# A change to a kernel

A Trainium2 kernel in Tile for eight cores. Each change is traced through the code before it is run; then its result is given, and at the end why.

## The inputs

From the reference program:

~~~python
D_MODEL = 2048
BATCH = 1
SEQ = 256
DEPTH = 1
HEAD_DIM = 128
A_HEADS = 8
DIL_PATTERNS = ((128, 1), (512, 4), (2048, 16))
B_Q_HEADS = 8
B_KV_HEADS = 2
GRID_W = 64
ROPE_THETA = 10000.0
Q_BLOCK = 128
NORM_EPS = 1e-6
PEER_HEADS = 8
PEER_N_KEYS = 128
PEER_N_EXPERTS = PEER_N_KEYS * PEER_N_KEYS
PEER_QUERY_DIM = 256
PEER_TOPK = 16
TOKEN_BLOCK = 128
A_WIDTH = A_HEADS * HEAD_DIM
B_Q_WIDTH = B_Q_HEADS * HEAD_DIM
B_KV_WIDTH = B_KV_HEADS * HEAD_DIM
MIX_WIDTH = A_WIDTH + B_Q_WIDTH
IN_COLS = 3 * A_WIDTH + B_Q_WIDTH + 2 * B_KV_WIDTH
kernel_name = "hybrid_dilated_gqa_peer_encoder"
_drawn_inputs = setup_float32
def setup_float32(seed: int = 0) -> dict:
    key = jax.random.key(0)
    ks = jax.random.split(key, 12)
    f32 = jnp.float32
    x = jax.random.normal(ks[0], (BATCH, SEQ, D_MODEL), f32)
    norm1_g = 1.0 + 0.02 * jax.random.normal(ks[1], (DEPTH, D_MODEL), f32)
    w_in = jax.random.normal(ks[2], (DEPTH, D_MODEL, IN_COLS), f32) * D_MODEL ** -0.5
    q_norm_g = 1.0 + 0.02 * jax.random.normal(ks[3], (DEPTH, HEAD_DIM), f32)
    k_norm_g = 1.0 + 0.02 * jax.random.normal(ks[4], (DEPTH, HEAD_DIM), f32)
    w_out = jax.random.normal(ks[5], (DEPTH, MIX_WIDTH, D_MODEL), f32) * MIX_WIDTH ** -0.5
    norm2_g = 1.0 + 0.02 * jax.random.normal(ks[6], (DEPTH, D_MODEL), f32)
    peer_w_query = jax.random.normal(ks[7], (DEPTH, D_MODEL, PEER_HEADS * PEER_QUERY_DIM), f32) * D_MODEL ** -0.5
    peer_sub_keys = jax.random.normal(ks[8], (DEPTH, PEER_HEADS, 2, PEER_N_KEYS, PEER_QUERY_DIM // 2), f32) * (PEER_QUERY_DIM // 2) ** -0.5
    peer_u = jax.random.normal(ks[9], (DEPTH, PEER_N_EXPERTS, D_MODEL), f32) * D_MODEL ** -0.5
    peer_v = jax.random.normal(ks[10], (DEPTH, PEER_N_EXPERTS, D_MODEL), f32) * PEER_HEADS ** -0.5
    final_norm_g = 1.0 + 0.02 * jax.random.normal(ks[11], (D_MODEL,), f32)
    return {"x": x, "norm1_g": norm1_g, "w_in": w_in, "q_norm_g": q_norm_g,
            "k_norm_g": k_norm_g, "w_out": w_out, "norm2_g": norm2_g,
            "peer_w_query": peer_w_query, "peer_sub_keys": peer_sub_keys,
            "peer_u": peer_u, "peer_v": peer_v, "final_norm_g": final_norm_g}
def setup_float32(seed=0):
    import zlib
    import numpy as np
    out = dict(_drawn_inputs(seed))
    spreads = {}
    factors = {'norm1_g': 3.409,
     'q_norm_g': 7.441,
     'k_norm_g': 8.0,
     'final_norm_g': 8.462,
     'norm2_g': 7.006}
    for name, (base, spread) in spreads.items():
        noise = np.random.default_rng([zlib.crc32(name.encode()), seed]).standard_normal(out[name].shape)
        drawn = base * np.exp(spread * noise) if base else spread * noise
        out[name] = __import__('jax').numpy.asarray(drawn.astype(out[name].dtype))
    for name, factor in factors.items():
        out[name] = (out[name] * factor).astype(out[name].dtype)
    return out
def setup_inputs():
    return {k: jnp.asarray(v).astype(jnp.bfloat16) for k, v in setup_float32(0).items()}
~~~

## The kernel

This version passes the check below. Parts that the changes do not touch are left out, as marked.

~~~python
import math
import ml_dtypes
import numpy as np
import concourse.bass as bass
from concourse import mybir
BF = mybir.dt.bfloat16
F32 = mybir.dt.float32
I32 = mybir.dt.int32
U32 = mybir.dt.uint32
FR = mybir.dt.float32r
A = mybir.AluOpType
AF = mybir.ActivationFunctionType
AX = mybir.AxisListType
G = [list(range(8))]
KB = 1024
EPS = 1e-6
SC = 128 ** -0.5
def input_shard_spec():
    return {
        "peer_u": (None, ("core_a", "core_b", "hbm"), None),
        "peer_v": (None, ("core_a", "core_b", "hbm"), None),
    }
def _consts():
    i = np.arange(128)
    ident = np.eye(128)
    iota = np.tile(i[None, :], (128, 1))
# ... lines 27 to 40 left out
    bias = np.stack([lm - 2.0 ** -(h + 1.0) * d for h in range(8)])
    bhi = bias.astype(ml_dtypes.bfloat16)
    bias = np.concatenate([bhi, (bias - bhi.astype(np.float64)).astype(ml_dtypes.bfloat16)], axis=2)
# ... lines 44 to 47 left out
    codes = np.tile(np.array(codes, dtype=np.int32)[None, :], (128, 1))
    return cb, rope, np.ascontiguousarray(bias), np.ascontiguousarray(codes)
SEG = ((0, 1, 16), (1, 2, 8), (2, 4, 5), (4, 8, 3), (8, 16, 1))
MAN = {mybir.EngineType.PE, mybir.EngineType.DVE, mybir.EngineType.Activation}
NC = sum((b - a) * n for a, b, n in SEG)
def exchange(tc, out, in_, stream=None, **kw):
    with tc.collective(replica_groups=G, shared_outs=[out], sems=1, stream=stream) as cc:
        (r,) = cc.sems
        n = cc.remote_dma_broadcast_einops(out, in_, remote_sem=r, **kw)
        cc.wait_inc(r, n, acquire=[out])
def kernel(tc, ins, outs):
# ... lines 59 to 66 left out
    with tc.sbuf_pool(name="big", bufs=1) as big, tc.sbuf_pool(name="sm", bufs=1) as sm, tc.psum_pool(name="ps", bufs=8) as pp:
        def ps(shape=(128, 512), dt=F32):
            return pp.tile(list(shape), dt, name="ps", tag="ps")
        def at(kb, shape, dt, name):
            return big.tile(list(shape), dt, name=name, offset=int(kb * KB))
        def st(shape, dt, name):
            return sm.tile(list(shape), dt, name=name)
        UT = [at(4 * i, [128, 8, 128, 2], BF, f"ut{i}") for i in range(16)]
# ... lines 75 to 94 left out
        bias = at(26, [128, 2, 384], BF, "bias")
# ... lines 96 to 103 left out
        def dep(x, y, sync=True):
            c = mybir.DependencyClass.Sync if sync else mybir.DependencyClass.NoSync
            tc.add_manual_dep(x.ins, y.ins.name, mybir.DependencyInfo(c, mybir.DependencyReason.DATA), reason="order")
# ... lines 107 to 116 left out
        def load_w(w, c0):
            for h in range(4):
                nc.sync.dma_start(out=w[:, 4 * h:4 * h + 4], in_=wi[:, 4 * h:4 * h + 4, bass.ds(pid * 128 + c0, 128)])
# ... lines 120 to 126 left out
        def load_late(g):
            def wva_(h):
                dep(nc.sync.dma_start(out=wva[:, 4 * h:4 * h + 4], in_=wi[:, 4 * h:4 * h + 4, bass.ds(pid * 128 + 2048, 128)]), g)
            dep(nc.sync.dma_start(out=bias[:], in_=bias_d[bass.ds(pid, 1)].rearrange("a p (h c) -> (a p) h c", h=2)), g)
            for h in (0, 2, 1, 3):
                wva_(h)
            wov = ins["w_out"][0].rearrange("(a R p) c -> p a R c", a=2, R=8)
            for a in (0, 1):
                for h in range(2):
                    dep(nc.sync.dma_start(out=wo[:, a, 4 * h:4 * h + 4], in_=wov[:, a, 4 * h:4 * h + 4, bass.ds(pid * 256, 256)]), g)
        def load_wq(qs, g):
            wqv = ins["peer_w_query"][0].rearrange("(R q i j) c -> R q i j c", R=8, q=8, i=16)
            for q in qs:
                d = nc.sync.dma_start(out=wq[:, q], in_=wqv[:, q, :, :, bass.ds(pid * 256, 256)])
                if g is not None:
                    dep(d, g)
        def load_skn(g):
            dep(nc.sync.dma_start(out=skn[:], in_=ins["peer_sub_keys"][0, bass.ds(pid, 1)].rearrange("a c n d -> n (a c) d")), g)
        def load_cb(g):
            dep(nc.sync.dma_start(out=cb[:, 1:7], in_=cbv[:, 1:7]), g)
            dep(nc.sync.dma_start(out=codes[:], in_=codes_d[:]), g)
        def load_u(i, gate=None):
            u = at(64 + 4 * i, [128, 4, 512], BF, f"u{i}")
            ul = ins["peer_u"][0, 128 * i:128 * i + 128].rearrange("(c el) (a f) -> el a c f", el=32, a=4)
            for a in range(4):
                d = nc.sync.dma_start(out=u[32 * a:32 * a + 32], in_=ul[:, a])
                if gate is not None:
                    dep(d, gate)
            return u
        def trans_u(i, u):
            uu = u[:].rearrange("p c f -> p (c f)").bitcast(U32).rearrange("p (c b q i) -> p q c b i", c=4, b=2, q=8)
            nc.vector.transpose(out=UT[i][:].rearrange("p q e j -> p (q e j)").bitcast(U32).rearrange("p (q c e) -> p q c e", q=8, c=4), in_=uu)
        us = []
# ... lines 160 to 173 left out
        def warm(n, src=None):
            p = ps()
            for _ in range(n):
                if src is None:
                    nc.tensor.matmul(p[:], lhsT=wz[:, 0:128], rhs=wz[:], start=True, stop=True)
                else:
                    nc.tensor.matmul(p[:, 0:256], lhsT=wzs[:], rhs=src, start=True, stop=True)
        rops = {}
        def rstd_of(ms, name, w=2, eps=True):
            if eps:
                m = st([ms.shape[0], w], F32, name + "m")
                nc.gpsimd.tensor_scalar(out=m[:], in0=ms, scalar1=EPS, scalar2=None, op0=A.add)
                ms = m[:]
            r = st([ms.shape[0], w], F32, name)
            rops[name] = nc.gpsimd.tensor_tensor(out=r[:], in0=ms, in1=nhalf[0:ms.shape[0], 0:w], op=A.pow)
            return r
        def diag(col, name):
            dg = at(24, [128, 2, 128], F32, name + "d") if name == "r1b" else st([128, 2, 128], F32, name + "d")
            for t in range(2):
                nc.vector.tensor_scalar(out=dg[:, t], in0=idf[:], scalar1=col[:, t:t + 1], scalar2=None, op0=A.mult)
            return dg
        def rowcast(col, name, dg):
            p = ps() if name == "r1b" else pr2
            nc.tensor.matmul(p[:, 0:256], lhsT=ones[:], rhs=dg[:].rearrange("p t n -> p (t n)"), start=True, stop=True)
            r = at(42, [128, 256], F32, name) if name == "r1b" else st([128, 256], F32, name)
            nc.scalar.copy(out=r[:], in_=p[:, 0:256])
            return r
# ... lines 201 to 204 left out
        dm = st([128, 4], F32, "dm")
        pkq = ps((128, 2, 192))
        def conv(dst, src, h):
            nc.vector.tensor_copy(out=dst[:, 4 * h:4 * h + 4], in_=src[:, 4 * h:4 * h + 4])
        with tc.manual_schedule(engines=MAN):
# ... lines 210 to 232 left out
            for h in range(4):
                conv(wkq[:, :, 64:192], wqb, h)
                for k in range(4 * h, 4 * h + 4):
                    for t in range(2):
                        nc.tensor.matmul(pkq[:, t], lhsT=xf[:, k, 128 * t:128 * t + 128], rhs=wkq[:, k], start=k == 0 and t == 0, stop=k == 15, skip_group_check=True)
            for t in range(2):
                nc.scalar.activation(out=(sqj if t else sqk)[:], in_=xt[t][:], func=AF.Square, scale=2048 ** -0.5, accum_out=ss1[:, t:t + 1])
            nc.scalar.copy(out=kvs[:], in_=pkq[:, :, 0:64])
            r1 = rstd_of(ss1[:], "r1")
        for t in range(2):
            nc.gpsimd.tensor_copy(out=xs[:, t], in_=xt[t][:, bass.ds(pid * 256, 256)])
        exchange(tc, kvr[:], kvs[:], stream="kv", repeat="R p a f -> S p R a f")
        def mktab(tab, g, after=None):
            o = nc.gpsimd.tensor_tensor(out=tab[:, 0], in0=rope[:, 0], in1=g[:].unsqueeze(1).to_broadcast([128, 2, 128]), op=A.mult)
            if after is not None:
                dep(o, after)
            for e in range(2):
                o = nc.gpsimd.tensor_tensor(out=tab[:, 1, :, e::2], in0=rope[:, 1, :, e::2], in1=g[:, 1 - e::2].unsqueeze(1).to_broadcast([128, 2, 64]), op=A.mult)
                if after is not None:
                    dep(o, after)
        mktab(tq, gq)
        def hd_pass(p, w, k0=0, k1=16):
            for k in range(k0, k1):
                nc.tensor.matmul(p[:, 0:256], lhsT=w[:, k], rhs=xf[:, k], start=k == 0, stop=k == 15)
# ... lines 257 to 259 left out
        def rope_src(i):
            if i == 0:
                return pkq[:, :, 64:192].rearrange("p t (s f) -> p t s f", s=2)
            return kvr[:, bass.ds(b4, 2)].rearrange("p s t f -> p t s f")
        def sv(a):
            return a.rearrange("p t (s f) -> p t s f", s=2)
        def rope_sq(i):
            q = rope_src(i)
            ssq = st([128, 2], F32, f"ssq{i}")
            for t in range(2):
                nc.scalar.activation(out=sqs[:].rearrange("p (s f) -> p s f", s=2), in_=q[:, t], func=AF.Square, scale=r1[:, t:t + 1], accum_out=ssq[:, t:t + 1])
            m = st([128, 2], F32, f"rn{i}m")
            nc.gpsimd.tensor_scalar(out=m[:], in0=ssq[:], scalar1=1.0 / 128, scalar2=EPS, op0=A.mult, op1=A.add)
            return rstd_of(m[:], f"rn{i}", 2, False)
        def rope_a(i, tab):
            q = rope_src(i)
            rop2 = at(16 + i, [128, 2, 128], F32, f"rop2{i}")
            for e in range(2):
                nc.vector.tensor_tensor(out=sv(rop2[:])[:, :, :, e::2], in0=q[:, :, :, 1 - e::2], in1=sv(tab[:, 1])[:, :, :, e::2], op=A.mult)
            return rop2
        def rope_b1(i, tab):
            ropd = at(18 + i, [128, 2, 128], F32, f"ropd{i}")
            nc.vector.tensor_tensor(out=sv(ropd[:]), in0=rope_src(i), in1=sv(tab[:, 0]), op=A.mult)
            return ropd
        def rope_b(i, tab, rop2):
            ropd = at(18 + i, [128, 2, 128], F32, f"ropd{i}")
            nc.vector.tensor_tensor(out=sv(ropd[:]), in0=rope_src(i), in1=sv(tab[:, 0]), op=A.mult)
            nc.vector.tensor_tensor(out=ropd[:], in0=ropd[:], in1=rop2[:], op=A.add)
            return ropd
        def rope_fin(i, ropd, rn):
            for t in range(2):
                if i:
                    nc.vector.tensor_scalar(out=ropd[:, t], in0=ropd[:, t], scalar1=rn[:, t:t + 1], scalar2=r1[:, t:t + 1], op0=A.mult, op1=A.mult)
                else:
                    nc.scalar.activation(out=ropd[:, t], in_=ropd[:, t], func=AF.Copy, scale=rn[:, t:t + 1])
        def rope_tr(i, ropd, p=None):
            p = p or ps()
            for t in range(2):
                nc.tensor.transpose(p[:, 128 * t:128 * t + 128], ropd[:, t], idf[:])
            qt = at(22 + i, [128, 256], FR, f"bT{i}")
            if i:
                nc.scalar.copy(out=qt[:], in_=p[:, 0:256])
            else:
                nc.scalar.activation(out=qt[:], in_=p[:, 0:256], func=AF.Copy, scale=SC)
            qkT[i] = qt
        mixr = []
# ... lines 306 to 310 left out
        with tc.manual_schedule(engines=MAN):
# ... lines 312 to 319 left out
            dg1 = diag(r1, "r1b")
            gdg = nc.vector.tensor_copy(out=dm[:, 0:1], in_=r1[:, 0:1])
            load_late(gdg)
            conv(wkf, wka, 3)
            hd_pass(pka, wkf, 12, 16)
            rd0 = rope_b(0, tq, rp0)
            rr0 = st([128, 2], F32, "rr0")
            rops["rr0"] = nc.gpsimd.tensor_tensor(out=rr0[:], in0=rn0[:], in1=r1[:], op=A.mult)
            mktab(tk, gk, rops["rr0"])
            g2f = st([128, 2], F32, "g2f")
            dep(nc.gpsimd.tensor_copy(out=g2f[:], in_=g2c[:]), rops["rr0"])
            rope_fin(0, rd0, rr0)
            pqa = ps()
            r1b = rowcast(r1, "r1b", dg1)
            for h in range(3):
                conv(wqf, wqa, h)
                hd_pass(pqa, wqf, 4 * h, 4 * h + 4)
            nc.scalar.copy(out=xhi[:, 0:4], in_=xf[:, 0:4])
            nc.vector.scalar_tensor_tensor(out=kaT[:], in0=pka[:, 0:256], scalar=SC, in1=r1b[:], op0=A.mult, op1=A.mult)
            dep(nc.gpsimd.tensor_copy(out=xhi[:, 8:12], in_=xf[:, 8:12]), rops["rr0"])
            conv(wqf, wqa, 3)
            hd_pass(pqa, wqf, 12, 16)
            rn1 = rope_sq(1)
            rope_tr(0, rd0)
            dep(nc.gpsimd.tensor_copy(out=xhi[:, 12:16], in_=xf[:, 12:16]), rops["rn1"])
            for t in range(2):
                dep(nc.gpsimd.tensor_scalar(out=vb[:, t].rearrange("p (s f) -> p s f", s=2), in0=kvr[:, bass.ds(b4 + 2, 2), t], scalar1=r1[:, t:t + 1], scalar2=None, op0=A.mult), rops["rn1"])
            nc.scalar.copy(out=xhi[:, 4:8], in_=xf[:, 4:8])
            rp1 = rope_a(1, tk)
            rd1 = rope_b1(1, tk)
            nc.vector.tensor_tensor(out=qaT[:], in0=pqa[:, 0:256], in1=r1b[:], op=A.mult)
            nc.vector.tensor_tensor(out=rd1[:], in0=rd1[:], in1=rp1[:], op=A.add)
            sA = [ps(), ps()]
            sB = [ps(), ps()]
            pk1 = ps()
            pva = [ps(), ps()]
            def va_pass(h):
                for t in range(2):
                    for k in range(4 * h, 4 * h + 4):
                        nc.tensor.matmul(pva[t][:, 0:128], lhsT=xhi[:, k, 128 * t:128 * t + 128], rhs=wva[:, k], start=k == 0, stop=k == 15)
            for t in range(2):
                for h in range(2):
                    nc.tensor.matmul(sA[t][:, 0:256], lhsT=idb, rhs=bias[:, h, 128 - 128 * t:384 - 128 * t], start=h == 0, stop=False)
            mx = st([128, 2, 2], F32, "mx")
            smx = st([128, 2, 2], F32, "smx")
            rc = st([128, 2, 2], F32, "rc")
            pe = [[at(58 + a + 0.5 * t, [128, 256], BF, f"pe{a}{t}") for t in range(2)] for a in range(2)]
            def smax(a, sc_):
                for t in range(2):
                    nc.vector.tensor_reduce(out=mx[:, a, t:t + 1], in_=sc_[t][:, 0:256], axis=AX.X, op=A.max, negate=True)
            def sexp(a, sc_):
                for t in range(2):
                    nc.scalar.activation(out=pe[a][t][:], in_=sc_[t][:, 0:256], func=AF.Exp, bias=mx[:, a, t:t + 1], scale=1.0, accum_out=smx[:, a, t:t + 1])
            def soft2(a, ts=(0, 1)):
                for t in ts:
                    nc.vector.reciprocal(out=rc[:, a, t:t + 1], in_=smx[:, a, t:t + 1])
                    nc.vector.tensor_scalar(out=pe[a][t][:], in0=pe[a][t][:], scalar1=rc[:, a, t:t + 1], scalar2=None, op0=A.mult)
            def ptr(a, t):
                p = ps((128, 2, 128), BF)
                for kt in range(2):
                    nc.tensor.transpose(p[:, kt], pe[a][t][:, 128 * kt:128 * kt + 128], idb)
                pT = at(60 + a + 0.5 * t, [128, 2, 128], BF, f"pT{a}{t}")
                (nc.scalar.copy if a and not t else nc.vector.tensor_copy)(out=pT[:], in_=p[:])
                return pT
            mr = [[None, None], [None, None]]
            def pv(a, t, pT, v):
                o = ps()
                for kt in range(2):
                    nc.tensor.matmul(o[:, 0:128], lhsT=v[:, kt], rhs=pT[:, kt], start=kt == 0, stop=kt == 1)
                mo = st([128, 128], BF, f"mo{a}{t}")
                g = (nc.vector.tensor_copy if a and t else nc.scalar.copy)(out=mo[:], in_=o[:, 0:128])
                mr[a][t] = at(128 + 4 * a + 2 * t, [128, 8, 128], BF, f"mr{a}{t}")
                exchange(tc, mr[a][t][:], mo[:], stream=f"m{a}{t}", repeat="R p t -> S p R t")
                return g
            for t in range(2):
                nc.tensor.matmul(sA[t][:, 0:256], lhsT=qaT[:, 128 * t:128 * t + 128], rhs=kaT[:], start=False, stop=True)
            va_pass(0)
            rope_fin(1, rd1, rn1)
# ... lines 398 to 406 left out
            va_pass(3)
            soft2(0)
            for t in range(2):
                nc.scalar.activation(out=va[:, t], in_=pva[t][:, 0:128], func=AF.Copy, scale=r1[:, t:t + 1])
            pTA = [ptr(0, 0), ptr(0, 1)]
            soft2(1)
            gate0 = pv(0, 0, pTA[0], va)
            gate1 = pv(0, 1, pTA[1], va)
            pT10 = ptr(1, 0)
            pT11 = ptr(1, 1)
            pv(1, 0, pT10, vb)
            gate1 = pv(1, 1, pT11, vb)
        load_wq(range(1), None)
        load_wq(range(1, 3), gate0)
        load_wq(range(3, 8), gate1)
        load_skn(gate1)
        iotai = st([128, 128], I32, "iotai")
        nc.gpsimd.iota(iotai[:], pattern=[[1, 128]], base=0, channel_multiplier=0)
        msk = st([128, 3], I32, "msk")
        for c, v in enumerate((-128, -256, 127)):
            nc.gpsimd.iota(msk[:, c:c + 1], pattern=[[0, 1]], base=v, channel_multiplier=0)
        m15 = st([128, 2], I32, "m15")
        for c, v in enumerate((240, 15)):
            nc.gpsimd.iota(m15[:, c:c + 1], pattern=[[0, 1]], base=v, channel_multiplier=0)
        iok = st([128, 2, 16, 16], BF, "iok")
        for c, v in enumerate((16, 1)):
            nc.gpsimd.iota(iok[:, c], pattern=[[v, 16], [0, 16]], base=0, channel_multiplier=0, allow_small_or_imprecise_dtypes=True)
        fgb = at(176, [128, 256], BF, "fgb")
        x1b = st([128, 2, 256], BF, "x1b")
        x1q = at(60, [128, 2, 256], BF, "x1q")
        hT = at(144, [128, 16, 256], BF, "hT")
        ohA = at(128, [128, 4, 128, 8], BF, "ohA")
        ohB = at(152, [128, 4, 128, 8], BF, "ohB")
        io8 = at(52, [128, 128, 8], BF, "io8")
        dep(nc.gpsimd.iota(io8[:], pattern=[[1, 128], [0, 8]], base=0, channel_multiplier=0, allow_small_or_imprecise_dtypes=True), gate1)
        gr_ = [at(136 + 4 * h, [128, 8, 16, 16], BF, f"grr{h}") for h in range(2)]
        gsth = [at(160 + 4 * h, [128, 8, 16, 16], BF, f"gst{h}") for h in range(2)]
        hh = [at(28 + 4 * h, [128, 16, 128], BF, f"hh{h}") for h in range(2)]
        V = [None] * 16
        def trans(i):
            trans_u(i, us[i])
        x1s = at(177, [128, 8, 2, 256], BF, "x1s")
        NRAW = 4
        def mm(i, p, q0, q1):
            for q in range(q0, q1):
                for j in range(2):
                    if i >= NRAW:
                        nc.tensor.matmul(p[:, 0:256], lhsT=UT[i][:, q, :, j], rhs=x1s[:, q, j], start=(q == 0 and j == 0), stop=(q == 7 and j == 1))
                        continue
                    for t in range(2):
                        nc.tensor.matmul(p[:, 128 * t:128 * t + 128], lhsT=UT[i][:, q, :, j], rhs=x1t[t][j][:, q], start=(q == 0 and j == 0 and t == 0), stop=(q == 7 and j == 1), skip_group_check=True)
        def evac(i, p, r2b):
            if i < NRAW:
                nc.scalar.activation(out=hT[:, i], in_=act[:, i], func=AF.Gelu_apprx_tanh)
            else:
                nc.scalar.activation(out=hT[:, i], in_=p[:, 0:256], func=AF.Gelu_apprx_tanh)
        def chunk(i, r2b):
            p = ps()
            mm(i, p, 0, 8)
            evac(i, p, r2b)
        with tc.manual_schedule(engines=MAN):
            px = [[ps(), ps()], [ps(), ps()]]
            wos = wo[:].rearrange("p a R (m j) -> p a R j m", j=2)
            xsv = xs[:].rearrange("p t (m j) -> p t j m", j=2)
            for t in range(2):
                for j in range(2):
                    nc.tensor.matmul(px[t][j][:, 0:128], lhsT=xsv[:, t, j], rhs=idb, start=True, stop=False)
            for t in range(2):
                for j in range(2):
                    for R in range(8):
                        nc.tensor.matmul(px[t][j][:, 0:128], lhsT=wos[:, 0, R, j], rhs=mr[0][t][:, R], start=False, stop=False)
            x1gs = [st([128, 2, 128], BF, f"x1g{t}") for t in range(2)]
            for t in range(2):
                for j in range(2):
                    for R in range(8):
                        nc.tensor.matmul(px[t][j][:, 0:128], lhsT=wos[:, 1, R, j], rhs=mr[1][t][:, R], start=False, stop=R == 7)
                    if j == 0:
                        gate = nc.vector.tensor_scalar(out=x1gs[t][:, 0], in0=px[t][0][:, 0:128], scalar1=g2f[:, 0:1], scalar2=None, op0=A.mult)
                        gx = gate
                    else:
                        gate = nc.scalar.activation(out=x1gs[t][:, 1], in_=px[t][1][:, 0:128], func=AF.Copy, scale=g2f[:, 1:2])
                    exchange(tc, x1t[t][j][:], x1gs[t][:, j], stream=f"x1{t}{j}", repeat="R (x i) t -> S (R i) x t", sizes=dict(i=16))
                for j in range(2):
                    nc.scalar.activation(out=x1q[:, j, 128 * t:128 * t + 128], in_=px[t][j][:, 0:128], func=AF.Square, scale=2048 ** -0.5)
            p = ps()
            for t in range(2):
                for j in range(2):
                    nc.tensor.matmul(p[:, t:t + 1], lhsT=x1q[:, j, 128 * t:128 * t + 128], rhs=onb[:], start=j == 0, stop=j == 1)
            ss2p = st([128, 2], F32, "ss2p")
            gate = nc.vector.tensor_scalar(out=ss2p[:], in0=p[:, 0:2], scalar1=EPS / 8, scalar2=None, op0=A.add)
            ss2r = st([128, 8, 2], F32, "ss2r")
            exchange(tc, ss2r[:], ss2p[:], stream="ss", repeat="R p t -> S p R t")
            us += [load_u(0, gate), load_u(1, gate)]
            for t in range(2):
                for j in range(2):
                    nc.scalar.copy(out=x1b[:, j, 128 * t:128 * t + 128], in_=px[t][j][:, 0:128])
            x1r = st([128, 8, 2, 32], BF, "x1r")
            exchange(tc, x1r[:], x1b[:], stream="xr", rearrange="R m j (S t) -> S m R j t")
            us += [load_u(i, gate) for i in range(2, 5)]
            load_cb(gate)
            us += [load_u(i, gate) for i in range(5, 14)]
            ss2 = st([128, 2], F32, "ss2")
            nc.vector.tensor_reduce(out=ss2[:], in_=ss2r[:].rearrange("p R t -> p t R"), axis=AX.X, op=A.add)
            r2 = rstd_of(ss2[:], "r2", 2, False)
            dg2 = diag(r2, "r2b")
            trans(0)
            qTb = at(132, [128, 2, 256], BF, "qTb")
            pq = [ps(), ps()]
            def query(t, j):
                sl = slice(128 * t, 128 * t + 128)
                for c in range(2):
                    for q in range(8):
                        nc.tensor.matmul(pq[c][:, sl], lhsT=wq[:, q, j, 128 * c:128 * c + 128], rhs=x1t[t][j][:, q], start=(q == 0 and j == 0), stop=(q == 7 and j == 1))
                    if t == 1 and j == 1:
                        nc.scalar.copy(out=qTb[:, c], in_=pq[c][:, 0:256])
            query(0, 0)
            query(0, 1)
            query(1, 0)
            skp = ps((128, 2, 128), BF)
            skT = st([128, 2, 128], BF, "skT")
            for c in range(2):
                nc.tensor.transpose(skp[:, c], skn[:, c], idb)
            nc.scalar.copy(out=skT[:], in_=skp[:])
            query(1, 1)
            trans(1)
            pr2 = ps()
            pc = [ps() for _ in range(4)]
            r2b = rowcast(r2, "r2b", dg2)
            p = ps()
            for t in range(2):
# ... lines 537 to 540 left out
            nc.vector.scalar_tensor_tensor(out=sci[:], in0=p[:].bitcast(I32).rearrange("p (a n) -> p a n", a=4), scalar=msk[:, 0:1], in1=iotai[:].unsqueeze(1).to_broadcast([128, 4, 128]), op0=A.bitwise_and, op1=A.bitwise_or)
            mm(0, pc[0], 0, 8)
            for q in range(0, 8, 4):
                for j in range(2):
                    for t in range(2):
                        nc.gpsimd.tensor_tensor(out=x1s[:, q:q + 4, j, 128 * t:128 * t + 128], in0=x1t[t][j][:, q:q + 4], in1=r2b[:, 128 * t:128 * t + 128].unsqueeze(1).to_broadcast([128, 4, 128]), op=A.mult)
            mm(1, pc[1], 0, 8)
            top = st([128, 2, 2, 16], F32, "top")
            scr = st([128, 4, 128], F32, "scr")
            tc4 = [(t, c) for t in range(2) for c in range(2)]
            for t, c in tc4:
                nc.vector.max(out=top[:, t, c, 0:8], in_=sc[:, 2 * t + c])
            trans(2)
            mm(2, pc[2], 0, 8)
            for t, c in tc4:
                nc.vector.match_replace(out=scr[:, 2 * t + c], in_to_replace=top[:, t, c, 0:8], in_values=sc[:, 2 * t + c], imm_value=-3e38)
            trans(3)
            mm(3, pc[3], 0, 8)
            act = at(152, [128, 4, 256], F32, "act")
            for i in range(4):
                nc.scalar.copy(out=act[:, i], in_=pc[i][:, 0:256])
                nc.gpsimd.tensor_tensor(out=act[:, i], in0=act[:, i], in1=r2b[:], op=A.mult)
            x1c = st([128, 2, 32, 8], BF, "x1c")
            for j in range(2):
                nc.gpsimd.tensor_copy(out=x1c[:, j], in_=x1r[:, :, j].rearrange("p c t -> p t c"))
            for t, c in tc4:
                nc.vector.max(out=top[:, t, c, 8:16], in_=scr[:, 2 * t + c])
            trans(4)
            idxi = st([128, 2, 2, 16], I32, "idxi")
            nc.vector.tensor_tensor(out=idxi[:].rearrange("p t c n -> p (t c n)"), in0=top[:].bitcast(I32).rearrange("p t c n -> p (t c n)"), in1=msk[:, 2:3].to_broadcast([128, 64]), op=A.bitwise_and)
            idr = at(54, [128, 2, 2, 16, 16], BF, "idr")
            for c in range(2):
                nc.scalar.copy(out=idr[:, c], in_=idxi[:, :, c].unsqueeze(3).to_broadcast([128, 2, 16, 16]))
            cand = st([128, 2, NC], F32, "cand")
            o = 0
            for a0, a1, nq in SEG:
                na = a1 - a0
                nc.vector.tensor_tensor(
                    out=cand[:, :, o:o + na * nq].rearrange("p t (a b) -> p t a b", a=na),
                    in0=top[:, :, 0, a0:a1].unsqueeze(3).to_broadcast([128, 2, na, nq]),
                    in1=top[:, :, 1, 0:nq].unsqueeze(2).to_broadcast([128, 2, na, nq]), op=A.add)
                o += na * nq
            ci = cand[:].bitcast(I32)
            nc.vector.scalar_tensor_tensor(out=ci, in0=ci, scalar=msk[:, 1:2], in1=codes[:].unsqueeze(1).to_broadcast([128, 2, NC]), op0=A.bitwise_and, op1=A.bitwise_or)
            best = st([128, 2, 16], F32, "best")
            for t in range(2):
                nc.vector.max(out=best[:, t, 0:8], in_=cand[:, t])
            nbm = st([128, 2], F32, "nbm")
            nc.vector.scalar_tensor_tensor(out=nbm[:], in0=best[:, :, 0], scalar=-1.0, in1=r2[:], op0=A.mult, op1=A.mult)
            for t in range(2):
                nc.vector.match_replace(out=scr[:, t, 0:NC], in_to_replace=best[:, t, 0:8], in_values=cand[:, t], imm_value=-3e38)
            for t in range(2):
                nc.vector.max(out=best[:, t, 8:16], in_=scr[:, t, 0:NC])
            gz = st([128, 2], F32, "gz")
            ge = st([128, 2, 16], F32, "ge")
            nc.scalar.activation(out=gz[:, 0:1], in_=nhalf[:, 0:1], func=AF.Exp)
            for t in range(2):
                nc.scalar.activation(out=ge[:, t], in_=best[:, t], func=AF.Exp, bias=nbm[:, t:t + 1], scale=r2[:, t:t + 1], accum_out=gz[:, t:t + 1])
            trans(5)
            pqi = st([128, 2, 2, 16], I32, "pqi")
            pqf = st([128, 2, 2, 16], BF, "pqf")
            for c in range(2):
                nc.vector.tensor_tensor(out=pqi[:, c], in0=best[:].bitcast(I32), in1=m15[:, c:c + 1].unsqueeze(2).to_broadcast([128, 2, 16]), op=A.bitwise_and)
            nc.vector.tensor_copy(out=pqf[:], in_=pqi[:])
            L = st([128, 2, 48], F32, "L")
            eq = at(130, [128, 2, 2, 16, 16], BF, "eq")
            trans(6)
            for c in range(2):
                nc.vector.tensor_tensor(out=eq[:, c], in0=pqf[:, c].unsqueeze(2).to_broadcast([128, 2, 16, 16]), in1=iok[:, c].unsqueeze(1).to_broadcast([128, 2, 16, 16]), op=A.is_equal)
            eqf = eq[:].rearrange("p c t a k -> p (c t a k)")
            nc.vector.tensor_tensor(out=eqf, in0=eqf, in1=idr[:].rearrange("p c t a k -> p (c t a k)"), op=A.mult)
            trans(7)
            eq4 = eq[:].rearrange("p c t a k -> p (c t) (a k)")
            for w in (128, 64, 32):
                nc.vector.tensor_tensor(out=eq4[:, :, 0:w], in0=eq4[:, :, 0:w], in1=eq4[:, :, w:2 * w], op=A.add)
            nc.vector.tensor_tensor(out=L[:].rearrange("p t (a k) -> p a t k", a=3)[:, 0:2], in0=eq[:, :, :, 0], in1=eq[:, :, :, 1], op=A.add)
            gr = st([128, 2], F32, "gr")
            nc.vector.reciprocal(out=gr[:], in_=gz[:])
            for t in range(2):
                nc.vector.tensor_scalar(out=L[:, t, 32:48], in0=ge[:, t], scalar1=gr[:, t:t + 1], scalar2=None, op0=A.mult)
            chunk(4, r2b)
            for i in range(4):
                evac(i, None, r2b)
            chunk(5, r2b)
            chunk(6, r2b)
            p7 = ps()
            mm(7, p7, 0, 4)
            p = ps()
            for t in range(2):
                nc.tensor.transpose(p[0:48, 128 * t:128 * t + 128], L[:, t], idf[:])
            LT = at(134, [48, 256], F32, "LT")
            gate2 = nc.scalar.copy(out=LT[:], in_=p[0:48, 0:256])
            mm(7, p7, 4, 8)
            evac(7, p7, r2b)
            Lr = st([128, 3, 32], F32, "Lr")
            exchange(tc, Lr[:], LT[:], stream="L", rearrange="R (a j) (S t) -> S (R j) a t", sizes=dict(a=3))
            us += [load_u(i, gate2) for i in range(14, 16)]
            trans(8)
            for i in range(16):
                V[i] = at(64 + 4 * i, [128, 2048], BF, f"v{i}")
            def load_v(i, h, g):
                d = nc.sync.dma_start(out=V[i][:, 1024 * h:1024 * h + 1024], in_=ins["peer_v"][0, 128 * i:128 * i + 128, 1024 * h:1024 * h + 1024])
                if g is not None:
                    dep(d, g)
            nLr = st([128, 2, 32], F32, "nLr")
            nc.gpsimd.tensor_scalar(out=nLr[:], in0=Lr[:, 1:3], scalar1=-1.0, scalar2=None, op0=A.mult)
            Lb = st([128, 3, 32], BF, "Lb")
            nc.vector.tensor_copy(out=Lb[:], in_=Lr[:])
            def onehots(b):
                sl = slice(8 * b, 8 * b + 8)
                nc.vector.tensor_tensor(out=ohA[:, b], in0=io8[:], in1=Lb[:, 0, sl].unsqueeze(1).to_broadcast([128, 128, 8]), op=A.is_equal)
                nc.vector.tensor_tensor(out=ohB[:, b, :, 4:8], in0=io8[:, :, 4:8], in1=Lb[:, 1, 8 * b + 4:8 * b + 8].unsqueeze(1).to_broadcast([128, 128, 4]), op=A.is_equal)
                nc.vector.tensor_tensor(out=ohB[:, b, :, 4:8], in0=ohB[:, b, :, 4:8], in1=Lb[:, 2, 8 * b + 4:8 * b + 8].unsqueeze(1).to_broadcast([128, 128, 4]), op=A.mult)
                for k in range(4):
                    t = 8 * b + k
                    if k < 2:
                        ab = sm.tile([128, 128], BF, name="ab", bufs=2)
                        nc.scalar.activation(out=ab[:], in_=cb[:, 1], func=AF.Abs, bias=nLr[:, 0, t:t + 1])
                        nc.scalar.activation(out=ohB[:, b, :, k], in_=ab[:], func=AF.Relu, bias=Lr[:, 2, t:t + 1], scale=nLr[:, 1, t:t + 1])
                    else:
                        nc.gpsimd.tensor_scalar(out=ohB[:, b, :, k], in0=cb[:, 1], scalar1=Lr[:, 1, t:t + 1], scalar2=Lr[:, 2, t:t + 1], op0=A.is_equal, op1=A.mult)
            def gmm(b):
                for u in range(2):
                    p = ps((128, 4, 128))
                    for t in range(4):
                        nc.tensor.matmul(p[:, t], lhsT=ohB[:, b, :, 4 * u + t], rhs=ohA[:, b, :, 4 * u + t], start=True, stop=True)
                    t0 = 8 * (b % 2) + 4 * u
                    gg = nc.scalar.copy(out=gsth[b // 2][:].rearrange("p s i t -> p t s i")[:, t0:t0 + 4], in_=p[:].rearrange("p t (s i) -> p t s i", s=8))
                if b % 2:
                    exchange(tc, gr_[b // 2][:], gsth[b // 2][:], stream=f"G{b // 2}", rearrange="R p S i t -> S p R i t")
                return gg
            trans(9)
            onehots(0)
            chunk(8, r2b)
            trans(10)
            onehots(1)
            chunk(9, r2b)
            gmm(0)
            trans(11)
            onehots(2)
            chunk(10, r2b)
            gate3 = gmm(1)
            trans(12)
            onehots(3)
            chunk(11, r2b)
            gmm(2)
            chunk(12, r2b)
            gmm(3)
            for i in range(13, 16):
                trans(i)
            for i in range(13, 16):
                chunk(i, r2b)
            for i in range(16):
                load_v(i, 0, gate2)
            dfg = nc.sync.dma_start(out=fgb[:], in_=ins["final_norm_g"][:].rearrange("(c f) -> c f", c=8).partition_broadcast(16))
            dep(dfg, gate2)
            for i in range(16):
                load_v(i, 1, gate3)
            T = (16, 8, 8)
            T0 = (0, 16, 24)
            part0 = [at(20 + 2 * g, [128, 8, 16, 8], BF, f"part0{g}") for g in range(2)]
            part12 = [at(24 + 2 * g, [128, 2, 8, 8, 8], BF, f"part12{g}") for g in range(2)]
            part = [part0, [p[:, 0] for p in part12], [p[:, 1] for p in part12]]
            pr = [[at((12, 16, 18)[h] + T[h] / 8 * g, [128, 8, T[h], 8], BF, f"pr{h}{g}") for g in range(2)] for h in range(3)]
            y = [ps(), ps(), ps()]
            mkf = at(36, [128, 128], F32, "mkf")
            nc.vector.tensor_copy(out=mkf[:], in_=cb[:, 2])
            yss = st([128, 3], F32, "yss")
            yr = [at(4 * h, [8 * T[h], 8, 256], BF, f"yr{h}") for h in range(3)]
            def hmul(h):
                for i in range(16):
                    o = hh[h][:, i]
                    o = o.rearrange("p (R t) -> p R t", R=8) if h == 0 else o.rearrange("p (a R t) -> p R a t", a=2, R=8)
                    a0, a1 = hT[:, i].rearrange("p (R t) -> p R t", R=8)[:, :, 16 * h:16 * h + 16], gr_[h][:, :, i]
                    if h:
                        a0, a1 = a0.rearrange("p R (a t) -> p R a t", a=2), a1.rearrange("p R (a t) -> p R a t", a=2)
                    nc.vector.tensor_tensor(out=o, in0=a0, in1=a1, op=A.mult)
            po0 = [part0[g][:].rearrange("p s t c -> p c (s t)") for g in range(2)]
            po3 = [part12[g][:].rearrange("p a s t c -> p c (a s t)") for g in range(2)]
            po = [po0, [p[:, :, 0:64] for p in po3], [p[:, :, 64:128] for p in po3], po3]
            def vmm(h, g, c0):
                n = 64 if h in (1, 2) else 128
                hx = hh[0] if h == 0 else hh[1]
                b0 = 64 if h == 2 else 0
                p = ps((128, 2, n))
                for c in range(2):
                    d0 = 256 * (c0 + c) + 128 * g
                    for i in range(16):
                        nc.tensor.matmul(p[:, c], lhsT=V[i][:, d0:d0 + 128], rhs=hx[:, i, b0:b0 + n], start=i == 0, stop=i == 15)
                e = nc.scalar.copy if (c0 // 2) % 2 else nc.vector.tensor_copy
                e(out=po[h][g][:, c0:c0 + 2], in_=p[:])
            def send(h, g):
                src = part0[g][:] if h == 0 else part[h][g]
                exchange(tc, pr[h][g][:], src, stream=f"p{g}", rearrange="R p S t c -> S p R t c")
            def ysum(h, g):
                yo = y[h][0:8 * T[h], 128 * g:128 * g + 128]
                for j in range(2):
                    nc.tensor.matmul(yo, lhsT=x1c[:, j, T0[h]:T0[h] + T[h]].rearrange("p t c -> p (t c)"), rhs=cb[:, 3 + 2 * g + j], start=j == 0, stop=False)
                for R in range(8):
                    nc.tensor.matmul(yo, lhsT=pr[h][g][:, R].rearrange("p t c -> p (t c)"), rhs=idb, start=False, stop=R == 7)
            def fin1(h):
                n = 8 * T[h]
                ysq = at(37 + h, [128, 256], F32, f"ysq{h}")
                nc.scalar.activation(out=ysq[0:n], in_=y[h][0:n, 0:256], func=AF.Square, scale=2048 ** -0.5, accum_out=yss[0:n, h:h + 1])
            def fin2(h):
                n = 8 * T[h]
                p = ps()
                nc.tensor.matmul(p[0:n, 0:1], lhsT=mkf[0:n, 0:n], rhs=yss[0:n, h:h + 1], start=True, stop=True)
                yt = st([n, 1], F32, f"yt{h}")
                nc.vector.tensor_scalar(out=yt[:], in0=p[0:n, 0:1], scalar1=EPS, scalar2=None, op0=A.add)
                r3 = rstd_of(yt[:], f"r3{h}", 1, False)
                yo = at(40 + 0.5 * h, [n, 256], BF, f"yo{h}")
                nc.vector.scalar_tensor_tensor(out=yo[:], in0=y[h][0:n, 0:256], scalar=r3[:, 0:1], in1=fgb[0:n], op0=A.mult, op1=A.mult)
                exchange(tc, yr[h][:], yo[:], stream="y", repeat="R p f -> S p R f")
            hmul(0)
            for g in range(2):
                for c0 in (0, 2):
                    vmm(0, g, c0)
            hmul(1)
            for g in range(2):
                for c0 in (0, 2):
                    vmm(3, g, c0)
            for g in range(2):
                for c0 in (4, 6):
                    vmm(0, g, c0)
                send(0, g)
            for c0 in (4, 6):
                vmm(1, 0, c0)
# ... lines 769 to 794 left out
~~~

## The check

Each version is built for the chip and then run in the instruction-level simulator with its race detector on. The run must end, and the outputs must be finite and agree with the reference within bounds. A version can fail by a data race, a semaphore race, a deadlock, NaN or inf, wrong values, a read of memory that it has not written, or a refusal by the build. The simulator fills memory that was never written with NaN and refuses most reads of bytes that still belong to an earlier tile. Tile gives a tile its slot at its first write; tiles of one tag take their slots in the order in which the code first writes them, while other ready work may be reordered; a deadlock over slots is found when the kernel is built.

## Change 1, to the kernel above

~~~diff
--- before.py
+++ after.py
@@ -419,7 +419,6 @@
         load_wq(range(1), None)
         load_wq(range(1, 3), gate0)
         load_wq(range(3, 8), gate1)
-        load_skn(gate1)
         iotai = st([128, 128], I32, "iotai")
         nc.gpsimd.iota(iotai[:], pattern=[[1, 128]], base=0, channel_multiplier=0)
         msk = st([128, 3], I32, "msk")
@@ -482,9 +481,10 @@
                         nc.tensor.matmul(px[t][j][:, 0:128], lhsT=wos[:, 1, R, j], rhs=mr[1][t][:, R], start=False, stop=R == 7)
                     if j == 0:
                         gate = nc.vector.tensor_scalar(out=x1gs[t][:, 0], in0=px[t][0][:, 0:128], scalar1=g2f[:, 0:1], scalar2=None, op0=A.mult)
-                        gx = gate
                     else:
                         gate = nc.scalar.activation(out=x1gs[t][:, 1], in_=px[t][1][:, 0:128], func=AF.Copy, scale=g2f[:, 1:2])
+                    if t == 0 and j == 1:
+                        us += [load_u(0, gate)]
                     exchange(tc, x1t[t][j][:], x1gs[t][:, j], stream=f"x1{t}{j}", repeat="R (x i) t -> S (R i) x t", sizes=dict(i=16))
                 for j in range(2):
                     nc.scalar.activation(out=x1q[:, j, 128 * t:128 * t + 128], in_=px[t][j][:, 0:128], func=AF.Square, scale=2048 ** -0.5)
@@ -496,12 +496,8 @@
             gate = nc.vector.tensor_scalar(out=ss2p[:], in0=p[:, 0:2], scalar1=EPS / 8, scalar2=None, op0=A.add)
             ss2r = st([128, 8, 2], F32, "ss2r")
             exchange(tc, ss2r[:], ss2p[:], stream="ss", repeat="R p t -> S p R t")
-            us += [load_u(0, gate), load_u(1, gate)]
-            for t in range(2):
-                for j in range(2):
-                    nc.scalar.copy(out=x1b[:, j, 128 * t:128 * t + 128], in_=px[t][j][:, 0:128])
-            x1r = st([128, 8, 2, 32], BF, "x1r")
-            exchange(tc, x1r[:], x1b[:], stream="xr", rearrange="R m j (S t) -> S m R j t")
+            load_skn(gate)
+            us += [load_u(1, gate)]
             us += [load_u(i, gate) for i in range(2, 5)]
             load_cb(gate)
             us += [load_u(i, gate) for i in range(5, 14)]
@@ -510,6 +506,11 @@
             r2 = rstd_of(ss2[:], "r2", 2, False)
             dg2 = diag(r2, "r2b")
             trans(0)
+            for t in range(2):
+                for j in range(2):
+                    dep(nc.scalar.copy(out=x1b[:, j, 128 * t:128 * t + 128], in_=px[t][j][:, 0:128]), rops["r2"])
+            x1r = st([128, 8, 2, 32], BF, "x1r")
+            exchange(tc, x1r[:], x1b[:], stream="xr", rearrange="R m j (S t) -> S m R j t")
             qTb = at(132, [128, 2, 256], BF, "qTb")
             pq = [ps(), ps()]
             def query(t, j):
@@ -582,6 +583,7 @@
                 o += na * nq
             ci = cand[:].bitcast(I32)
             nc.vector.scalar_tensor_tensor(out=ci, in0=ci, scalar=msk[:, 1:2], in1=codes[:].unsqueeze(1).to_broadcast([128, 2, NC]), op0=A.bitwise_and, op1=A.bitwise_or)
+            trans(5)
             best = st([128, 2, 16], F32, "best")
             for t in range(2):
                 nc.vector.max(out=best[:, t, 0:8], in_=cand[:, t])
@@ -596,7 +598,7 @@
             nc.scalar.activation(out=gz[:, 0:1], in_=nhalf[:, 0:1], func=AF.Exp)
             for t in range(2):
                 nc.scalar.activation(out=ge[:, t], in_=best[:, t], func=AF.Exp, bias=nbm[:, t:t + 1], scale=r2[:, t:t + 1], accum_out=gz[:, t:t + 1])
-            trans(5)
+            trans(6)
             pqi = st([128, 2, 2, 16], I32, "pqi")
             pqf = st([128, 2, 2, 16], BF, "pqf")
             for c in range(2):
@@ -604,15 +606,16 @@
             nc.vector.tensor_copy(out=pqf[:], in_=pqi[:])
             L = st([128, 2, 48], F32, "L")
             eq = at(130, [128, 2, 2, 16, 16], BF, "eq")
-            trans(6)
             for c in range(2):
                 nc.vector.tensor_tensor(out=eq[:, c], in0=pqf[:, c].unsqueeze(2).to_broadcast([128, 2, 16, 16]), in1=iok[:, c].unsqueeze(1).to_broadcast([128, 2, 16, 16]), op=A.is_equal)
+            trans(7)
             eqf = eq[:].rearrange("p c t a k -> p (c t a k)")
             nc.vector.tensor_tensor(out=eqf, in0=eqf, in1=idr[:].rearrange("p c t a k -> p (c t a k)"), op=A.mult)
-            trans(7)
             eq4 = eq[:].rearrange("p c t a k -> p (c t) (a k)")
             for w in (128, 64, 32):
                 nc.vector.tensor_tensor(out=eq4[:, :, 0:w], in0=eq4[:, :, 0:w], in1=eq4[:, :, w:2 * w], op=A.add)
+                if w == 128:
+                    trans(8)
             nc.vector.tensor_tensor(out=L[:].rearrange("p t (a k) -> p a t k", a=3)[:, 0:2], in0=eq[:, :, :, 0], in1=eq[:, :, :, 1], op=A.add)
             gr = st([128, 2], F32, "gr")
             nc.vector.reciprocal(out=gr[:], in_=gz[:])
@@ -623,19 +626,21 @@
                 evac(i, None, r2b)
             chunk(5, r2b)
             chunk(6, r2b)
-            p7 = ps()
-            mm(7, p7, 0, 4)
+            chunk(7, r2b)
+            p8 = ps()
+            mm(8, p8, 0, 3)
             p = ps()
             for t in range(2):
                 nc.tensor.transpose(p[0:48, 128 * t:128 * t + 128], L[:, t], idf[:])
             LT = at(134, [48, 256], F32, "LT")
             gate2 = nc.scalar.copy(out=LT[:], in_=p[0:48, 0:256])
-            mm(7, p7, 4, 8)
-            evac(7, p7, r2b)
+            mm(8, p8, 3, 8)
+            evac(8, p8, r2b)
+            trans(9)
+            trans(10)
             Lr = st([128, 3, 32], F32, "Lr")
             exchange(tc, Lr[:], LT[:], stream="L", rearrange="R (a j) (S t) -> S (R j) a t", sizes=dict(a=3))
             us += [load_u(i, gate2) for i in range(14, 16)]
-            trans(8)
             for i in range(16):
                 V[i] = at(64 + 4 * i, [128, 2048], BF, f"v{i}")
             def load_v(i, h, g):
@@ -669,26 +674,25 @@
                 if b % 2:
                     exchange(tc, gr_[b // 2][:], gsth[b // 2][:], stream=f"G{b // 2}", rearrange="R p S i t -> S p R i t")
                 return gg
-            trans(9)
             onehots(0)
-            chunk(8, r2b)
-            trans(10)
+            chunk(9, r2b)
+            trans(11)
             onehots(1)
-            chunk(9, r2b)
+            chunk(10, r2b)
             gmm(0)
-            trans(11)
+            trans(12)
             onehots(2)
-            chunk(10, r2b)
+            chunk(11, r2b)
             gate3 = gmm(1)
-            trans(12)
+            trans(13)
             onehots(3)
-            chunk(11, r2b)
+            chunk(12, r2b)
             gmm(2)
-            chunk(12, r2b)
+            trans(14)
+            trans(15)
+            chunk(13, r2b)
             gmm(3)
-            for i in range(13, 16):
-                trans(i)
-            for i in range(13, 16):
+            for i in range(14, 16):
                 chunk(i, r2b)
             for i in range(16):
                 load_v(i, 0, gate2)
@@ -706,6 +710,9 @@
             mkf = at(36, [128, 128], F32, "mkf")
             nc.vector.tensor_copy(out=mkf[:], in_=cb[:, 2])
             yss = st([128, 3], F32, "yss")
+            epst = st([128, 1], F32, "epst")
+            nc.gpsimd.memset(epst[:], EPS)
+            nc.scalar.activation(out=dm[:, 0:1], in_=epst[:], func=AF.Sqrt)
             yr = [at(4 * h, [8 * T[h], 8, 256], BF, f"yr{h}") for h in range(3)]
             def hmul(h):
                 for i in range(16):
@@ -747,10 +754,9 @@
                 p = ps()
                 nc.tensor.matmul(p[0:n, 0:1], lhsT=mkf[0:n, 0:n], rhs=yss[0:n, h:h + 1], start=True, stop=True)
                 yt = st([n, 1], F32, f"yt{h}")
-                nc.vector.tensor_scalar(out=yt[:], in0=p[0:n, 0:1], scalar1=EPS, scalar2=None, op0=A.add)
-                r3 = rstd_of(yt[:], f"r3{h}", 1, False)
+                nc.scalar.activation(out=yt[:], in_=p[0:n, 0:1], func=AF.Sqrt, bias=epst[0:n, 0:1])
                 yo = at(40 + 0.5 * h, [n, 256], BF, f"yo{h}")
-                nc.vector.scalar_tensor_tensor(out=yo[:], in0=y[h][0:n, 0:256], scalar=r3[:, 0:1], in1=fgb[0:n], op0=A.mult, op1=A.mult)
+                nc.vector.scalar_tensor_tensor(out=yo[:], in0=y[h][0:n, 0:256], scalar=yt[:, 0:1], in1=fgb[0:n], op0=A.divide, op1=A.mult)
                 exchange(tc, yr[h][:], yo[:], stream="y", repeat="R p f -> S p R f")
             hmul(0)
             for g in range(2):
~~~

### Trace

1. The hunks in the diff's order.
- `load_skn(gate1)` is removed from before the last manual block.
- `gx` is removed. `load_u(0, gate)` moves into the t=0, j=1 trip, where it writes u0 at 64–68 KiB.
- `load_skn(gate)` and `load_u(1, gate)` follow the `ss` exchange. The x1b copies and the `xr` exchange leave this place.
- Those copies reappear after `trans(0)`, each with a dep on `rops["r2"]`.
- `trans(5)` moves up behind `codes`, `trans(6)` behind the exps, `trans(7)` behind the is_equal pair, and `trans(8)` into the w=128 trip.
- Chunk 7 becomes whole, and the split around LT is now chunk 8 (`p8`, tag `ps`). `trans(9)` and `trans(10)` follow.
- In the onehots section the transposes and chunks 9 to 13 move earlier: `trans(13)` before `onehots(3)`, then `trans(14)` and `trans(15)` before `gmm(3)`.
- `epst` is new, with a gpsimd memset and a dummy Sqrt into `dm`.
- fin2 uses a ScalarE Sqrt and a divide in place of a pow and a multiply.

2. skn. Its new gate is the ss2p write, and its first reader is `nc.tensor.transpose(skp[:, c], skn[:, c], idb)`, still later in the code. The reader's wait on the DMA is a tracked read-after-write. The skn name and bytes are the same; its placement line is left out.

3. u0 early. Could u0 land on something still read by the t=1 trip? The t=1 matmuls read `wos`, `mr[1][1]` and xs. mr[1][1] lies at 134 KiB, outside 64–68. The offsets of wo and xs stand in left-out lines, so nothing is claimed there. `us` still receives u0 before u1, so `us[0]` is right if the left-out lines 160–173 add none, as the old order also required. `gate` at that moment is the j=1 activation, already bound.

4. x1b later. The PSUM tag has 8 slots. First writes run px 4, p for ss2 1, pq 2, skp 1, which is 8. The ninth, pr2, needs a release. The x1b copies are the last readers of px and come earlier on ScalarE than the skT copy. Their dep is `rops["r2"]`, set inside `rstd_of(ss2[:], "r2", 2, False)`, which needs the `ss` exchange and the VectorE reduce; none of these needs pr2. The DVE `trans(0)` waits on u0. No cycle arises. x1r is still filled before x1c reads it, through `acquire=[out]`.

5. trans(5) to trans(8). UT[i] occupies 4i to 4i+4 KiB: [128, 8, 128, 2] bf16 is 2048 × 2 = 4096 bytes. UT[5] is 20–24, UT[6] 24–28, UT[7] 28–32, UT[8] 32–36. Live tiles at that time from the printed list include eq at 130–132, idr at 54–56, act at 152–156 and io8 at 52–54. None meets 20–36. hh0 at 28 and hh1 at 32 are first written in hmul, after the last chunk. The bias tile at 26 was read in an earlier block. These moves close.

6. Chunk 8 split. `mm(8, p8, 0, 3)` starts at q=0, j=0 and `mm(8, p8, 3, 8)` stops at q=7, j=1. The transposes between go to another `ps` tile, so to another bank, and p8's group is undisturbed. `trans(8)` precedes it on DVE. LT at 134–135 does not touch UT[9] (36–40) or UT[10] (40–44); r1b at 42 was last read by the qaT product.

7. Onehots section. VectorE is in `MAN`, so under `tc.manual_schedule(engines=MAN)` its order is the code's order. The new order is trans(9), trans(10), onehots(0), trans(11), onehots(1), trans(12), onehots(2), trans(13), onehots(3), trans(14), trans(15). Addresses: UT[11] is 44–48, UT[12] 48–52, UT[13] 52–56, UT[14] 56–60, UT[15] 60–64.

8. What holds 52–56 KiB? `io8 = at(52, [128, 128, 8], BF, "io8")`: 128 × 8 × 2 = 2048 bytes, so 52–54. `idr = at(54, ...)`: 2·2·16·16·2 = 2048 bytes, so 54–56. Both lie wholly inside UT[13]. idr's last read is the eq product, long past. io8 is read by every onehots call: `ohA[:, b], in0=io8[:]` and `in0=io8[:, :, 4:8]`, for b = 0, 1, 2 and 3.

9. Does b=3 read io8 after UT[13] is written? The text puts `trans(13)`, which performs the first write of UT[13], before `onehots(3)`. In the old order `onehots(3)` came first and `for i in range(13, 16): trans(i)` came after it, so io8 was dead by then.

10. Following it. UT[13] gets its bytes at its first write, the DVE transpose of `trans(13)`. Those bytes belong to io8 until io8's release, which depends on all io8's accessors, including the two VectorE instructions of `onehots(3)`. These stand behind `trans(13)` in the fixed VectorE order. So `trans(13)` waits for io8's release, and that release waits for an instruction behind `trans(13)`. Neither can proceed; this does not depend on any DMA timing. No line rewrites io8: its only writer is the single `iota` before the block.

11. UT[14] and UT[15]: pe at 58–60, pT at 60–62 and x1q at 60–61 have their readers earlier, so they close.

12. Tail. `nc.gpsimd.memset(epst[:], EPS)` precedes the Sqrt that reads epst, across engines, with a tracked dependency. `func=AF.Sqrt, bias=epst[0:n, 0:1]` reads PSUM on ScalarE, which the Trainium skill's PSUM page permits. yt becomes sqrt(ms + EPS); `op0=A.divide` by yt gives the same value as the old pow of −0.5. The Trainium skill names a hardware divide among VectorE's ALU operations. The `dm` write goes to a column whose printed later use is none. The tail closes.

13. Weighing. The only fault found is the circular wait over 52–54 KiB between UT[13] and io8, certain on every schedule since VectorE's order is fixed, and one that slot assignment meets while the kernel is built. A stale-byte read would be the alternative only if the slot were granted early, and the release rule excludes that. The expected failure is a deadlock found by the build.

Verdict before the run: it deadlocks (chance of passing: 4 in 100).

### Result

The version deadlocked.

~~~text
concourse.bass_interp.DeadlockException: Deadlock detected!
Tile ut13_123 (needed by I-1410, InstStreamTranspose from kernel.py::158) is waiting for a slot of tag 'offset=53248 bytes=4096 bufs=1 align_bytes=32' of pool 'big' (bufs=1); live tiles on the bytes of that tag's free slots: io8_635.
Tile v13_1285 (needed by I-1538, InstDMACopy from kernel.py::647) is waiting for a slot of tag 'offset=118784 bytes=4096 bufs=1 align_bytes=32' of pool 'big' (bufs=1); all of that tag's slots are held by u13_829.
Tile v14_1286 (needed by I-1539, InstDMACopy from kernel.py::647) is waiting for a slot of tag 'offset=122880 bytes=4096 bufs=1 align_bytes=32' of pool 'big' (bufs=1); all of that tag's slots are held by u14_1262.
Tile v15_1287 (needed by I-1540, InstDMACopy from kernel.py::647) is waiting for a slot of tag 'offset=126976 bytes=4096 bufs=1 align_bytes=32' of pool 'big' (bufs=1); all of that tag's slots are held by u15_1267.
If the tiles on a line above must be live at the same time, raise bufs= for their tag or give some of them another tag.
If tiles on the same bytes must be live at the same time, give one of them other bytes, for example with offset= or a larger ring window.
Core 0, ins I-1411, InstTensorTensor from kernel.py::656 deadlocked waiting for instruction I-1410, InstStreamTranspose from kernel.py::158 to start in instruction I-1411
Core 0, ins I-1412, InstTensorTensor from kernel.py::657 deadlocked waiting for instruction I-1411, InstTensorTensor from kernel.py::656 to start in instruction I-1412
Core 0, ins I-1413, InstTensorTensor from kernel.py::658 deadlocked waiting for instruction I-1412, InstTensorTensor from kernel.py::657 to complete in instruction I-1413
Core 0, ins I-1452, InstStreamTranspose from kernel.py::158 deadlocked waiting for instruction I-1413, InstTensorTensor from kernel.py::658 to start in instruction I-1452
[cut]
~~~

## Trying a fix

Steps 8 to 10 found this fault: `ut13_123` needs the 4096 bytes at 53248, where `io8_635` is live, and I-1410 precedes its reader I-1411. The repair must put the last `io8` reads, in `onehots(3)`, before `trans(13)`; swapping these two calls keeps every other move.

~~~diff
--- before.py
+++ after.py
@@ -685,6 +685,6 @@
             chunk(11, r2b)
             gate3 = gmm(1)
+            onehots(3)
             trans(13)
-            onehots(3)
             chunk(12, r2b)
             gmm(2)
~~~

All `io8` reads now precede `trans(13)` on VectorE, so its release no longer depends on that transpose. `chunk(13)` still follows it, and UT[14] and UT[15] start at 56 KiB, past `io8`. The `v13` to `v15` waits should clear once u13 to u15 are transposed. The remaining risk is a fault hidden behind the build deadlock: the later `xr` exchange, early u0 over bytes placed in left-out lines, or the Sqrt and divide in the tail. None shows a cycle in the printed code. Chance of passing: 88 in 100.

The patched version stopped with an error in the simulator.

~~~text
concourse.bass_interp.WorkerFailure: Worker process crashed during simulation: 1 (exit code 1), 2 (exit code 1), 4 (exit code 1), 5 (exit code 1), 6 (exit code 1), 7 (exit code 1), 8 (exit code 1)
Worker 1 raised NotImplementedError: DVE TensorScalarPtr wait:S[Activation_88]>=110 out=[dt.bfloat16@yo0_2234_set:[[256, 128], [1, 256]]] in=[dt.float32@ps_1568_set:[[512, 128], [1, 256]], dt.float32@yt0_2232_set:[[1, 128], [1, 1]], dt.bfloat16@fgb_629_set:[[256, 128], [1, 256]]] op0=AluOpType.divide reverse0=False op1=AluOpType.mult reverse1=False apply_transpose=False is_tensor_scalar_addr=False is_scalar_tensor_tensor=True is_tensor_tensor_scan=False negate_second_output=False  update:S[DVE_88]++1 layer=timed_kernel: divide has no VectorE implementation on trn2 (neuron-cc rejects it); use G [cut]
(The other workers' errors are in this exception's `raised`, and on stderr.)
~~~

### A second try, on top of the first

The first fault is gone: the build ended and the run reached the tail, where a fault shows that the deadlock hid. Worker 1 names a DVE instruction writing `yo0_2234_set` from `ps_1568_set`, `yt0_2232_set` and `fgb_629_set` with `op0=AluOpType.divide`, and says that divide has no VectorE implementation on trn2; its advice is cut. That is the last computation of `fin2`, where the change set `op0=A.divide` with `scalar=yt[:, 0:1]`. Step 12 passed it wrongly. GpSimd cannot take over, since `y[h]` lies in PSUM. The repair has to supply 1/sqrt as a factor: `nc.vector.reciprocal`, which the kernel already uses on `smx` and `gz`, turns `yt` into its reciprocal in place, and `op0` becomes `A.mult`. The Sqrt stays. No other printed line divides.

~~~diff
--- before.py
+++ after.py
@@ -756,6 +756,7 @@
                 yt = st([n, 1], F32, f"yt{h}")
                 nc.scalar.activation(out=yt[:], in_=p[0:n, 0:1], func=AF.Sqrt, bias=epst[0:n, 0:1])
+                nc.vector.reciprocal(out=yt[:], in_=yt[:])
                 yo = at(40 + 0.5 * h, [n, 256], BF, f"yo{h}")
-                nc.vector.scalar_tensor_tensor(out=yo[:], in0=y[h][0:n, 0:256], scalar=yt[:, 0:1], in1=fgb[0:n], op0=A.divide, op1=A.mult)
+                nc.vector.scalar_tensor_tensor(out=yo[:], in0=y[h][0:n, 0:256], scalar=yt[:, 0:1], in1=fgb[0:n], op0=A.mult, op1=A.mult)
                 exchange(tc, yr[h][:], yo[:], stream="y", repeat="R p f -> S p R f")
             hmul(0)
~~~

The output instruction returns to the two multiplies of the passing kernel, and its factor is again (mean square + EPS) to the power −0.5. `reciprocal` stands between the ScalarE write of `yt` and the VectorE read, both tracked, and needs no new bytes. EPS keeps the root above zero. The remaining risk is a race from the moved `xr` exchange or the early u0. Chance of passing: 88 in 100.

The patched version passed the check.

The pass confirms the two hunks together; neither was tested alone in a passing run, and the patched version was not run on a chip. Both faults are cured. The first try's "must" was too strict: the swap adds only the order of `onehots(3)` before `trans(13)`, and giving `io8` other bytes, as the message proposes, would also have broken the cycle. Given up are `trans(13)` ahead of `onehots(3)` and the fused divide; the Sqrt and the other moves stay. For the second fault the earlier EPS addition with `rstd_of(yt[:], f"r3{h}", 1, False)` and the multiply was another mend, at the cost of the Sqrt.

## Why change 1 failed

The deciding rule comes from the check's text: a tile takes its bytes at its first write. The message shows that the tile already there holds them while its readers are still to run. Before the change `trans(13)` came after `onehots(3)`, which protected the overlap.

The second fault has its own rule, from the second run's message: VectorE has no divide on trn2. The pow and multiply kept clear of it.

On a chip. The build stops while the instructions are being ordered, so no program exists and nothing reaches a chip.

The trace in hindsight. Steps 8 to 10 decided the first fault. Step 4's sentence "The ninth, pr2, needs a release" is true, but its count takes in this block alone. `warm`, `ptr` and `pv` earlier also take tag `ps`, so all eight slots are reused from the earlier blocks and px itself needs releases too; the conclusion of no cycle there stands, as the patched version passes with that order unchanged.

Step 3 rested on left-out lines for `wo` and `xs`, and the t=1 trip reads no `xs`: the matmuls on `xsv` stand in an earlier loop. Step 12 closed `A.divide` from a hardware divide among ALU operations. The run of the first try refused that instruction, so "The tail closes" was false, and the one fault that step 13 found was not the only one in the change. The patched version passes with a reciprocal and a multiply.

To carry over. When a first write of a fixed-offset tile is moved earlier on an engine with manual order, list every earlier tile on its bytes and check that no read or write of such a tile stands behind that first write in the engine's order, or waits for something that does. When an instruction's operation is changed, check that the engine offers that operation for that instruction; a divide among the ALU's operations does not settle it.
